# A change to a kernel

A Trainium2 kernel in raw Bass. Each change is traced through the code before it is run; then its result is given, and at the end why.

## The inputs

From the reference program:

~~~python
D_MODEL = 1024
BATCH = 1
SEQ = 256
DEPTH = 2
CTX_LEN = 256
GRID_W = 64
EPS = 1e-6
NA_HEADS = 8
NA_HEAD_DIM = 64
NA_WIDTH = NA_HEADS * NA_HEAD_DIM
NA_WIN_ROWS = 8
NA_WIN_COLS = 16
ROPE_THETA = 10000.0
ROT_HALF = NA_HEAD_DIM // 2
HG_HEADS = 4
HG_KEY_DIM = 128
HG_VAL_DIM = 128
HG_KEY_WIDTH = HG_HEADS * HG_KEY_DIM
HG_VAL_WIDTH = HG_HEADS * HG_VAL_DIM
HG_CHUNK = 64
GATE_FLOOR = 1e-30
IN_WIDTH = 3 * NA_WIDTH + 3 * HG_KEY_WIDTH + 2 * HG_VAL_WIDTH + 2 * D_MODEL
N_EXPERTS = 16
N_GROUPS = 4
EXPERTS_PER_GROUP = N_EXPERTS // N_GROUPS
TOP_K = 2
EXPERT_FF = 512
MASK_VALUE = -1e9
kernel_name = "hybrid_na_hgrn2_grouped_moe_dit"
_drawn_inputs = setup_inputs
def setup_inputs(seed: int = 0) -> dict:
    key = jax.random.key(seed)
    ks = jax.random.split(key, 24)
    D = D_MODEL
    def nrm(k, shape, scale):
        return jax.random.normal(k, shape, jnp.float32) * scale
    return {
        'x': nrm(ks[0], (BATCH, SEQ, D), 1.0),
        'c': nrm(ks[1], (BATCH, D), 1.0),
        'ctx': nrm(ks[2], (BATCH, CTX_LEN, D), 1.0),
        'c_ctx': nrm(ks[3], (D,), 1.0),
        'w_ada': nrm(ks[4], (DEPTH, D, 6 * D), 0.5 * D ** -0.5),
        'b_ada': nrm(ks[5], (DEPTH, 6 * D), 0.02),
        'norm1_g': 1.0 + nrm(ks[6], (DEPTH, D), 0.02),
        'w_in': nrm(ks[7], (DEPTH, D, IN_WIDTH), D ** -0.5),
        'na_rel_bias': nrm(ks[8], (DEPTH, NA_HEADS, 2 * NA_WIN_ROWS - 1, 2 * NA_WIN_COLS - 1), 0.1),
        'hg_lower_fwd': nrm(ks[9], (DEPTH, HG_KEY_WIDTH), 0.1),
        'hg_lower_bwd': nrm(ks[10], (DEPTH, HG_KEY_WIDTH), 0.1),
        'hg_norm_g': 1.0 + nrm(ks[11], (DEPTH, HG_VAL_DIM), 0.02),
        'w_na_o': nrm(ks[12], (DEPTH, NA_WIDTH, D), NA_WIDTH ** -0.5),
        'w_hg_o': nrm(ks[13], (DEPTH, HG_VAL_WIDTH, D), HG_VAL_WIDTH ** -0.5),
        'w_out': nrm(ks[14], (DEPTH, D, D), D ** -0.5),
        'norm2_g': 1.0 + nrm(ks[15], (DEPTH, D), 0.02),
        'w_router': nrm(ks[16], (D, N_EXPERTS), D ** -0.5),
        'router_bias': nrm(ks[17], (N_EXPERTS,), 0.01),
        'w_gate': nrm(ks[18], (DEPTH, N_EXPERTS, D, EXPERT_FF), D ** -0.5),
        'w_up': nrm(ks[19], (DEPTH, N_EXPERTS, D, EXPERT_FF), D ** -0.5),
        'w_down': nrm(ks[20], (DEPTH, N_EXPERTS, EXPERT_FF, D), EXPERT_FF ** -0.5),
        'final_g': 1.0 + nrm(ks[21], (D,), 0.02),
    }
def setup_inputs(seed=0):
    import zlib
    import numpy as np
    out = dict(_drawn_inputs(seed))
    spreads = {}
    factors = {'norm1_g': 3.862,
     'na_rel_bias': 6.673,
     'hg_lower_fwd': 5.843,
     'hg_lower_bwd': 8.0,
     'hg_norm_g': 4.19,
     'final_g': 7.61,
     'norm2_g': 3.032}
    for name, (base, spread) in spreads.items():
        noise = np.random.default_rng([zlib.crc32(name.encode()), seed]).standard_normal(out[name].shape)
        drawn = base * np.exp(spread * noise) if base else spread * noise
        out[name] = __import__('jax').numpy.asarray(drawn.astype(out[name].dtype))
    for name, factor in factors.items():
        out[name] = (out[name] * factor).astype(out[name].dtype)
    return out
~~~

## The kernel

This version passes the check below. Parts that the changes do not touch are left out, as marked.

~~~python
import itertools
import numpy as np
import concourse.bass as bass
from concourse import mybir
from contextlib import ExitStack
D = 1024
SEG = 256
TOK = 2 * SEG
DEPTH = 2
P = 128
KT = D // P
GRID_W = 64
# ... lines 13 to 17 left out
N_EXPERTS = 16
# ... lines 19 to 21 left out
SLOTS = 4
# ... lines 23 to 42 left out
C_IDENT, C_ONES, C_ROT, C_COS, C_SIN, C_WMUL, C_WNEG, C_IOTA, C_BEFORE = 0, 128, 256, 384, 640, 896, 960, 1024, 1152
C_N = 1280
def build(nc, A, out, stop=99):
    f32, f32r, u8, i32 = mybir.dt.float32, mybir.dt.float32r, mybir.dt.uint8, mybir.dt.int32
    ALU, ACT, AX = mybir.AluOpType, mybir.ActivationFunctionType, mybir.AxisListType
    V, S, G, T = nc.vector, nc.scalar, nc.gpsimd, nc.tensor
    at = [(nc.sbuf_base + 31) // 32 * 32]
# ... lines 50 to 69 left out
    pick2 = fixed("pick2", [P, 8])
    pick_expert = fixed("pick_expert", [P, N_EXPERTS])
# ... lines 72 to 87 left out
    epsv = fixed("epsv", [P, 1])
    unused_std = scraps[:, 2:3]
# ... lines 90 to 95 left out
    ident = const[:, C_IDENT:C_IDENT + P]
# ... lines 97 to 217 left out
    GATE, UP, DOWN = range(3)
    LANE = ((5, 1), (0, 3), (2, 4))
    LANES = SLOTS + 2
    slab_at = [ring_at + 16 * KB * i for i in range(SLOTS)] + [A0 + 92 * KB, A0 + 76 * KB]
    assert slab_at[4] + 16 * KB <= nc.sbuf_usable_end
    FIRST, AGAIN = (6, 7, 0, 1, 2, 3, 4, 5, 8), tuple(range(LANES))
    LATE_ORDER = [(0, GATE), (0, UP)]
    for e in range(1, N_EXPERTS):
# ... lines 226 to 231 stand in the diff
    gap_slab = [fixed(f"gap_slab{i}", [P, SLOT], offset=A0 + (24, 44, 60)[i] * KB) for i in range(3)]
    square_late = fixed("square_late", [P, 2 * KT, SEG], offset=A0)
# ... lines 234 to 238 left out
    which = fixed("which", [P, 4, 2, N_EXPERTS], offset=A0 + 28 * KB)
# ... lines 240 to 251 left out
    token_table = nc.dram_tensor("token_table", (TOK, D), f32, kind="Internal").ap()
    skew_table = nc.dram_tensor("skew_table", (DEPTH, P, NA_HEADS * 8 * GRID_W), f32, kind="Internal").ap()
    expert_table = nc.dram_tensor("expert_table", (N_EXPERTS * DEALT, D), f32, kind="Internal").ap()
    names = """const_loaded vec_loaded x_loaded tables_loaded bias_loaded out_stored psum_ready side_ready blanks_ready cond_ready
        pick2_ready ada_row ada_mod
# ... lines 257 to 264 left out
        group_picked group_weighted hidden_ready upper_kept group_spread rstd_ready gated cols_kept hidden_kept lower_kept hi_kept lo_kept first_half_spent first_halves_there sums_turned early_rows late_rows
# ... lines 266 to 272 left out
    with ExitStack() as ctx:
        sem = {n: ctx.enter_context(nc.semaphore(n)) for n in names}
        slot_full = [ctx.enter_context(nc.semaphore(f"slot_full{i}")) for i in range(len(FIRST))]
# ... lines 276 to 280 left out
        def slot_of(key):
            return loads.index(key)
# ... lines 283 to 286 left out
        for l in range(DEPTH):
# ... lines 288 to 300 left out
            for ph, n in ((2 * l, N_EXPERTS), (2 * l + 1, (OVER_ROUNDS, 3)[l] * N_EXPERTS)):
# ... lines 302 to 304 left out
                keys = [("moe", ph, e, k) for e, k in (LATE_ORDER if ph == 2 else [(e, k) for e in range(n) for k in range(3)])]
                loads += keys
                turn = (None, tuple(range(SLOTS)), FIRST, AGAIN)[ph]
# ... lines 308 to 310 left out
        def full(key):
            n = slot_of(key)
            return slot_full[lane[n]], 16 * lane[:n + 1].count(lane[n])
        def loads_before(ph):
            b = slot_of(("moe", ph, 0, 0))
            counts = [lane[:b].count(i) for i in range(len(FIRST))]
# ... lines 317 to 365 left out
        spent_by = ((("gate_done", 1), ("up_done", 1), ("y_done", 2)),
# ... lines 367 to 369 left out
        def total(ph, i, name, e, k):
            per = signals[name]
            static = sum(worth(p, name) for p in range(max(1, ph // 2 * 2), ph)) + 4 * per + per * e + k
            return sem[name], (static if i is None else i * (4 * per) + static)
# ... lines 374 to 383 left out
        def close_phase(engine, who, ph):
            for name in signalled_by[ph // 2][who]:
                engine.wait_ge(*total(ph, None, name, phases[ph][1] - 1, signals[name]))
# ... lines 387 to 484 left out
        def dealt(x, k, half=None):
            y = x.rearrange("p (k c) -> p k c", k=k)
            return y if half is None else y[:, :, half * P // 2:(half + 1) * P // 2]
        def in_turn(x, k):
            return x.rearrange("p (c k) -> p k c", k=k)
        def halves(x, h):
# ... lines 491 to 493 left out
        def _(pe):
            def open_bank(key, who, side=False, at=None):
                if side and at is not None:
# ... lines 497 to 499 left out
                elif at is not None:
# ... lines 501 to 513 left out
                if in_bank[b] is not None:
# ... lines 515 to 523 left out
            pe.wait_ge(sem["const_loaded"], 16)
            pe.wait_ge(sem["cond_ready"], 1)
            def ada_rows(n, at=None, side=False):
                g, slabs = ada_group(n)
                first, last = n == slabs[0], n == slabs[-1]
                key = ("ada", g)
                pe.wait_ge(*full(ada_loads[n]))
                w = ada_place(n).rearrange("p (k n) -> p k n", k=KT)
                if first:
                    open_bank(key, "ada_row", at=at, side=side)
                elif side:
                    sides[0] += 1
                    ready[key] = (ready[key][0], sides[0], "side_ready")
                else:
                    jobs[0] += 1
                    ready[key] = (ready[key][0], jobs[0], "psum_ready")
                o = bank[ready[key][0]]
                a = COND_AT - 2 * slabs.index(n)
                for k in range(KT):
                    r = 32 * (k % 4)
                    mm = T.matmul(o[r:r + 32, :], cond[:, k, a:a + 32], w[:, k, :], start=(first and k < 4),
                                  stop=(last and k >= 4))
                mm.then_inc(sem["side_ready" if side else "psum_ready"], 1)
                if n >= len(front_slab):
                    slot_spent[slot_of(ada_loads[n])] = (sem["psum_ready"], jobs[0])
            def ada_turn(n, at=None, side=False):
# ... lines 550 to 552 left out
                if g == 0:
                    pe.wait_ge(sem["pick2_ready"], 2)
                for j in range(4):
                    mm = T.matmul(o[:, 8 * j:8 * j + 8], adarow[:, g % 2, j * P:(j + 1) * P], pick2[:],
# ... lines 557 to 566 left out
            def spread_rstd(count, lo):
# ... lines 568 to 572 left out
                for t in range(lo // P, 4):
                    mm = T.matmul(o[:, t * P:(t + 1) * P], token_rstd[:, t:t + 1].to_broadcast([P, P]), ident, start=True, stop=True)
                mm.then_inc(sem["psum_ready"], 1)
            def tokens_by_halves(l, s, who, hi, lo, there=None):
                outs = [open_bank(("in", l, s, t), who) for t in range(4)]
                for k in range(KT):
                    key, _, w_low, w_high = near_row(l, s, k)
                    pe.wait_ge(sem["way_high"], way_no(l, s, k))
                    for x, name in ((hi, "tile_high"), (lo, "tile_low")):
                        if there is not None:
                            pe.wait_ge(sem[name], there + k + 1)
                        for t, o in enumerate(outs):
                            mm = T.matmul(o[:, :], x(k, t), w_high[:], start=(k == 0 and x is hi), stop=False)
# ... lines 586 to 592 left out
            def features_by_halves(l, s, who, hi, lo, there=None, first=0, beside=None):
# ... lines 594 to 596 left out
                for k in range(KT):
                    key, _, w_low, w_high = near_row(l, s, k)
                    pe.wait_ge(sem["way_high"], way_no(l, s, k))
                    for x, name in ((hi, "tile_high"), (lo, "tile_low")):
                        if there is not None:
                            pe.wait_ge(sem[name], there + k + 1)
                        for c, o in enumerate(outs):
                            mm = T.matmul(o[:, first:TOK], w_high[:, c * P:(c + 1) * P], x(k), start=(k == 0 and x is hi),
# ... lines 605 to 619 left out
            for l in range(DEPTH):
                if stop <= 10 * l + 1:
                    break
                lo = 0 if l == 0 else SEG
# ... lines 624 to 632 stand in the diff
                        if k == 0:
                            ada_rows(1, 2, side=True)
                            ada_rows(3, 2, side=True)
# ... lines 636 to 739 left out
                if l == 0:
                    ada_rows(4)
                    ada_rows(5)
# ... lines 743 to 884 left out
                def x_as_rows(half):
                    for t in range(2):
# ... lines 887 to 889 left out
                        for j in range(4):
                            mm = T.matmul(bank[b][:, j * P:(j + 1) * P], xT[:, 4 * half + j, SEG + t * P:SEG + (t + 1) * P],
                                          ident, start=(j == 0), stop=False)
# ... lines 893 to 895 left out
                if l == 1:
                    pe.wait_ge(sem["pick2_ready"], 4)
# ... lines 898 to 911 left out
                if l == 0:
                    pe.wait_ge(sem["pick2_ready"], 3)
# ... lines 914 to 1037 left out
                def join_tokens():
# ... lines 1039 to 1056 left out
                    def spread_segments():
# ... lines 1058 to 1060 left out
                        for sg in range(2):
                            pe.wait_ge(sem["rstd_found"], stds_before(2) + sg + 1)
                            for t in range(2 * sg, 2 * sg + 2):
                                mm = T.matmul(o[:, t * P:(t + 1) * P], token_rstd[:, t:t + 1].to_broadcast([P, P]), ident,
# ... lines 1065 to 1071 left out
                    for t in range(4):
# ... lines 1073 to 1077 left out
                        for d in range(KT):
                            c = d % 2 * SEG + t % 2 * P
                            mm = T.transpose(bank[t // 2 * 4 + d // 2][:, c:c + P], tok_rows[0][:, t, d * P:(d + 1) * P], ident)
# ... lines 1081 to 1084 left out
                def experts(ph):
# ... lines 1086 to 1093 left out
                    def turn_pick(i, e):
                        pe.wait_ge(*total(ph, i, "spread_ready", e - 1, 1))
                        for t in tiles:
                            mm = T.transpose(bank[4][:, t * P:(t + 1) * P], pickw[:, e % 2, t, :], ident)
                        mm.then_inc(sem["pickw_turned"], 1)
                    def turn_rows(i, e):
                        for half in range(2):
                            pe.wait_ge(*total(ph, i, "rows_ready", e, half + 1))
                            for j in range(4):
                                d = 4 * half + j
                                mm = T.transpose(bank[2 + half][:, j * P:(j + 1) * P], picked_rows[:, d * P:(d + 1) * P],
                                                 ident)
# ... lines 1106 to 1153 left out
                    def expert(i, e, last):
# ... lines 1155 to 1162 left out
                        for j in range(4):
                            mm = T.transpose(bank[5][:, j * P:(j + 1) * P], acts[:, j * P:(j + 1) * P], ident)
# ... lines 1165 to 1189 left out
                def narrow_experts(ph):
                    filled = loads_before(ph)
                    def weights(i, e, g):
                        m = LATE_ORDER.index((e, g)) if ph == 2 else 3 * e + g
                        turn = FIRST if ph == 2 else AGAIN
                        at = turn[m % len(turn)]
# ... lines 1196 to 1202 stand in the diff
                        for k in parts:
                            d = 2 * (e % 4) + k
# ... lines 1205 to 1209 left out
                    def turn_pairs(i, e):
                        pe.wait_ge(*total(ph, i, "group_weighted", e + 3, 1))
                        for pair in range(2):
                            for n, t in enumerate(tiles):
                                mm = T.transpose(bank[2][:, pair * SEG + n * P:pair * SEG + (n + 1) * P],
                                                 pickw4[:, t, pair * P:(pair + 1) * P], ident)
                        mm.then_inc(sem["pairs_turned"], 4)
                    def into_hidden(i, e, n):
                        pe.wait_ge(*total(ph, i, "cols_kept", e - e % 4 + 3, 1))
                        gate, up = weights(i, e, 0), weights(i, e, 1)
# ... lines 1220 to 1225 stand in the diff
                            if ph == 2 and e == 0 and k == KT // 2 - 1:
                                mm.then_inc(sem["first_half_spent"], 1)
                        mm.then_inc(sem["hidden_done"], 1)
                    def turn_hidden(i, e):
                        pe.wait_ge(*total(ph, i, "hidden_ready", e, 1))
                        pe.wait_ge(*total(ph, i, "hidden_kept", e - 1, 1))
                        if i is not None:
                            T.transpose(bank[1][:, 3 * P:4 * P], ident, ident)
                        for j in range(4):
                            mm = T.transpose(bank[1][:, j * 64:(j + 1) * 64], hidden[64:128, j * P:(j + 1) * P],
                                             ident[64:128, 64:128])
# ... lines 1237 to 1247 left out
                    def scatter(i, e, n, last=False, halves=(0, 1)):
                        pe.wait_ge(*total(ph, i, "group_spread", e - e % 4 + 3, 1))
                        for half in halves:
                            pe.wait_ge(*total(ph, i, "hi_kept", e, half + 1))
                            for t in range(2):
                                w = 512 // len(pair_hi[half])
                                for c, part in enumerate(pair_hi[half]):
                                    T.matmul(bank[4 + 2 * half + t][:, c * w:(c + 1) * w], spread4[:, n, e % 4 // 2, t * P:(t + 1) * P],
                                             part[:], start=False, stop=False)
# ... lines 1257 to 1265 left out
                        elif halves[-1] == 1:
                            mm.then_inc(sem["pairs_scattered"], 2)
                    open_phase(pe, "pe", ph)
                    if ph % 2 == 0:
# ... lines 1270 to 1274 left out
                        for e in range(N_EXPERTS):
# ... lines 1276 to 1284 left out
                            if e > 2:
                                p = e - 3 - (e - 3) % 2
                                scatter(None, p, p // 4 % 2, halves=((e - 3) % 2,))
# ... lines 1288 to 1293 left out
                        scatter(None, N_EXPERTS - 4, 1, halves=(1,))
# ... lines 1295 to 1312 left out
                else:
                    scatter = narrow_experts(2)
                pe.wait_ge(sem["crowd_ready"], l + 1)
                crowded = pe.value_load(crowd_int[0:1, 0:1])
                with pe.If(crowded > dealt_first[l]):
# ... lines 1318 to 1320 left out
                    else:
                        scatter(None, N_EXPERTS - 2, 1)
                        close_phase(pe, "pe", 2)
                        narrow_experts(3)
                        for n in range(4):
                            T.matmul(bank[4 + n][:, 0:64], ones[0:64, :], ident[0:64, 64:128], start=False, stop=True)\
                             .then_inc(sem["sums_done"], 1)
                with pe.Else():
                    if l == 1:
                        scatter(None, N_EXPERTS - 2, 1, last=True)
                        close_phase(pe, "pe", 2)
                    skip_phase(pe, "pe", 2 * l + 1)
                for ph in ((1,), (2, 3))[l]:
                    for m in range(3 * phases[ph][1]):
                        e, kind = LATE_ORDER[m] if ph == 2 else (m // 3, m % 3)
                        name, k = spent_by[l][kind]
                        slot_spent[slot_of(("moe", ph, 0, 0)) + m] = total(ph, None, name, e, k)
                if l == 0:
# ... lines 1339 to 1342 left out
                    continue
            if stop > 30:
                idle_products(bank[0][:, 0:SEG], 4)
                for b in range(4):
                    pe.wait_ge(sem["early_rows"], b // 2 + 1)
                    pe.wait_ge(sem["late_rows"], b // 2 + 1)
                    for k in range(2):
                        for t in range(2):
                            mm = T.transpose(bank[b][:, k * SEG + t * P:k * SEG + (t + 1) * P],
                                             y_rows[:, t, (2 * b + k) * P:(2 * b + k + 1) * P], ident)
                    mm.then_inc(sem["sums_turned"], 1)
        @block.sync
        def _(sp):
            sp.dma_start(vec[:], A["vec"]).then_inc(sem["vec_loaded"], 16)
            sp.dma_start(xT[:], A["xT"].rearrange("(k p) n -> p k n", p=P)).then_inc(sem["x_loaded"], 16)
            sp.dma_start(const[:], A["const"]).then_inc(sem["const_loaded"], 16)
# ... lines 1359 to 1366 left out
            def fill(n):
                src, k = source(loads[n])
                sp.dma_start(ring[:, lane[n], :].rearrange("p (k n) -> p k n", k=k), src)\
                    .then_inc(slot_full[lane[n]], 16)
            flat = [A[w].rearrange("l e (p k) n -> (l e) p k n", p=P) for w in ("w_gate", "w_up", "w_down")]
            by_pairs = A["w_down"].rearrange("l e (h p j) n -> (l e) p h j n", h=2, j=2)
            def fill_first(m, part=None):
                at, (e, kind) = FIRST[m % len(FIRST)], LATE_ORDER[m]
                k = (KT, KT, 4)[kind]
                ks = slice(0, k) if part is None else slice(part * k // 2, (part + 1) * k // 2)
                there = sem["first_halves_there"] if part == 0 else slot_full[at]
                sp.dma_start(narrow_slab[at][:].rearrange("p (k n) -> p k n", k=k)[:, ks, :], flat[kind][N_EXPERTS + e][:, ks, :])\
                    .then_inc(there, 16)
            def fill_front(n):
                sp.dma_start(front_slab[n][:].rearrange("p (k n) -> p k n", k=KT), source(ada_loads[n])[0])\
                    .then_inc(slot_full[FRONT_LANE + n], 16)
# ... lines 1383 to 1395 left out
            for l in range(DEPTH):
# ... lines 1397 to 1401 left out
                while n < gap_loads:
# ... lines 1403 to 1416 left out
                    if loads[n] == ("in", 1, 11):
                        sp.wait_ge(sem["og_ready"], 8)
                        for m in range(2):
                            fill_first(m)
# ... lines 1421 to 1425 left out
                def fill_expert(m, expert):
# ... lines 1427 to 1429 left out
                    sp.dma_start(to.rearrange("p (k n) -> p k n", k=k), src).then_inc(slot_full[s], 16)
                def fill_spent(ph, i, e, m):
                    name, k = spent_by[l][(m - (SLOTS, LANES)[l]) % 3]
                    sp.wait_ge(*total(ph, i, name, e + (m - (SLOTS, LANES)[l]) // 3, k))
                def fill_slab(e, kind):
                    to, (there, _) = expert_slab(e, kind)
                    if kind == DOWN:
                        sp.dma_start(to[:].rearrange("p (h j n) -> p h j n", h=2, j=2), by_pairs[e]).then_inc(there, 16)
                    else:
                        sp.dma_start(to[:].rearrange("p (k n) -> p k n", k=KT), flat[kind][e]).then_inc(there, 16)
# ... lines 1440 to 1446 left out
                if l == 0:
# ... lines 1448 to 1452 left out
                    for e, kind in ((0, GATE), (0, UP), (1, GATE), (0, DOWN), (1, UP), (1, DOWN)):
                        i = LANE[kind][e]
                        if (e, kind) == (0, DOWN):
                            fill_gap(10)
                        if (e, kind) == (1, UP):
# ... lines 1458 to 1465 left out
                        elif i == LANE[GATE][0]:
# ... lines 1467 to 1470 left out
                        fill_slab(e, kind)
                    def refill(e, kind, over, count):
                        if e + 2 < N_EXPERTS:
                            sp.wait_ge(sem[over], count)
                            fill_slab(e + 2, kind)
                    first_after = {lane[slot_of(("in", 1, s))]: slot_of(("in", 1, s)) for s in (3, 4, 5, 6)}
                    first_lane = lane[slot_of(("in", 1, 3))]
                    for e in range(-1, N_EXPERTS):
                        if e + 1 < N_EXPERTS:
                            refill(e + 1, GATE, "up_over", e + 2)
                            refill(e + 1, UP, "up_over", e + 2)
                        if e >= 0:
                            refill(e, DOWN, "down_over", 2 * e + 2)
# ... lines 1484 to 1490 left out
                    for i in range(SLOTS):
                        if i != first_lane:
                            sp.sem_inc(slot_full[i], 16)
                else:
                    for m in range(2, 3 * N_EXPERTS):
                        at = FIRST[m % len(FIRST)]
                        if m >= len(FIRST):
                            if m == AT_HALF[0]:
                                sp.wait_ge(sem["first_half_spent"], 1)
                                for early in AT_HALF:
                                    fill_first(early, 0)
                            e, kind = LATE_ORDER[m - len(FIRST)]
                            name, k = spent_by[l][kind]
# ... lines 1504 to 1508 left out
                        elif at == FIRST[-1]:
                            sp.wait_ge(sem["h_ready"], KT * 4)
# ... lines 1511 to 1516 stand in the diff
                with sp.If(crowded > dealt_first[l]):
                    if l == 0:
                        for i in range(SLOTS):
                            sp.wait_ge(slot_full[i], 16 * loads_before(1)[i])
# ... lines 1521 to 1532 left out
                with sp.Else():
                    for i in range((SLOTS, LANES)[l]):
                        sp.wait_ge(slot_full[i], 16 * loads_before(2 * l + 1)[i])
                        sp.sem_inc(slot_full[i], 16 * 3 * phases[2 * l + 1][1] // (SLOTS, LANES)[l])
                        if l == 0 and i == first_lane:
                            sp.sem_inc(slot_full[i], 16)
# ... lines 1539 to 1544 left out
            if stop <= 30:
                for i in range(LANES):
                    sp.wait_ge(slot_full[i], 16 * lane[:n].count(i))
# ... lines 1548 to 1556 left out
        def _(act):
# ... lines 1558 to 1570 left out
            def norm(key, count, lo, tail, ahead=None):
                act.wait_ge(sem["blanks_ready"], 2)
                S.activation(unused_std[:], epsv[:], ACT.Sqrt)
# ... lines 1574 to 1587 left out
            def finish_norm(key, count, lo):
# ... lines 1589 to 1591 left out
                S.activation(token_std[:, lo // P:4], result(key)[:, lo // P:4], ACT.Sqrt, scale=1.0 / D, bias=epsv[:, 0:1])\
# ... lines 1593 to 1606 left out
            def head_std(l, h, lo):
                act.wait_ge(*is_ready(("oms", l, h)))
                S.activation(std_of(l, h), result(("oms", l, h))[:, lo:TOK], ACT.Sqrt, scale=1.0 / P,
                             bias=epsv[:, 0:1]).then_inc(sem["hg_std"], 1)
# ... lines 1611 to 1613 left out
            for l in range(DEPTH):
# ... lines 1615 to 1947 left out
                def join_tokens():
                    for t in range(4):
                        if t == 3:
                            S.activation(unused_std[:], epsv[:], ACT.Sqrt)
# ... lines 1952 to 1962 left out
                def segment_std(sg):
# ... lines 1964 to 1966 left out
                    S.activation(token_std[:, 2 * sg:2 * sg + 2], result(key)[:, 0:2], ACT.Sqrt, scale=1.0 / D,
                                 bias=epsv[:, 0:1]).then_inc(sem["norm_std"], 1)
                def experts(ph):
                    filled = loads_before(ph)[0]
                    def split_high(i, e, g):
                        m = 3 * e + g
                        s = m % SLOTS
                        full_at = 16 * (filled + m // SLOTS + 1)
                        act.wait_ge(slot_full[s], full_at if i is None else i * 48 + full_at)
# ... lines 1976 to 2024 left out
                def narrow_experts(ph):
                    def keep_cols(i, e, n, b):
                        act.wait_ge(*total(ph, i, "cols_gathered", e, 1))
                        act.wait_ge(*total(ph, i, "hidden_done", e - e % 4 - (5 if i is None else 1), 1))
                        S.activation(picked[:, n, 2 * (e % 4):2 * (e % 4) + 2, :].rearrange("p k c -> p (k c)"),
                                     bank[b][:, :], ACT.Copy).then_inc(sem["cols_kept"], 1)
                    def keep_gated(i, e):
# ... lines 2032 to 2041 stand in the diff
                                a = slice(half * 512 + c * w, half * 512 + (c + 1) * w)
                                op = S.activation(part[:], y_pair[:, (e // 2) % 2, a], ACT.Copy,
                                                  scale=pair_weight[:, n, e % 4 // 2:e % 4 // 2 + 1])
                            op.then_inc(sem["hi_kept"], 1)
# ... lines 2046 to 2050 left out
                    if ph % 2 == 0:
# ... lines 2052 to 2055 left out
                        for e in range(N_EXPERTS):
                            keep_gated(None, e)
                            if e + 4 < N_EXPERTS:
                                keep_cols(None, e + 4, (e // 4 + 1) % 2, 2)
# ... lines 2060 to 2066 stand in the diff
                        for e in range(4):
                            keep_gated(i, e)
                            keep_hidden(i, e)
                            if e % 2 == 1:
                                keep_high(i, e - 1, 0)
# ... lines 2072 to 2079 stand in the diff
                    if l == 0:
                        act.wait_ge(sem["rows_back"], 16)
# ... lines 2082 to 2094 stand in the diff
                        .then_inc(sem["square_ready"], 1)
                act.wait_ge(sem["square_added"], sums_before(4) + 1)
                S.activation(row_stds, row_sums, ACT.Sqrt, scale=1.0 / D, bias=epsv[:, 0:1]).then_inc(sem["norm_std"], 1)
# ... lines 2098 to 2109 left out
        def _(pool):
            for l in range(DEPTH):
# ... lines 2112 to 2114 left out
                def decays(hp, unit, u):
# ... lines 2116 to 2122 left out
                    stays, moves = halves(x[:, 0, 0:na, :], h), halves(x[:, 1, 0:na, :], h)
                    for way, (p, off) in enumerate(((pf, 1), (pb, 0))):
                        left, right = halves(p[:, r, off:off + SEG], h)
# ... lines 2126 to 2137 left out
                if l:
                    continue
# ... lines 2140 to 2169 left out
        def _(dve):
# ... lines 2171 to 2176 left out
            V.memset(epsv[:], EPS).then_inc(sem["blanks_ready"], 1)
            V.memset(chosen_and_blank[:, 4, :], 0.0).then_inc(sem["blanks_ready"], 1)
            V.memset(first_index[:], 0).then_inc(sem["blanks_ready"], 1)
            V.memset(router[:, :, N_EXPERTS:32], 0.0).then_inc(sem["pick2_ready"], 1)
# ... lines 2181 to 2188 left out
            V.tensor_tensor(lowtmp[:, 4], lowtmp[:, 1], lowtmp[:, 3], ALU.mult)
            link(V.tensor_tensor(lowtmp[:, 5], lowtmp[:, 2], lowtmp[:, 3], ALU.mult))
            V.tensor_tensor(lower[:, :, 0], lowtmp[:, 4], lowtmp[:, 4], ALU.subtract)
# ... lines 2192 to 2201 stand in the diff
                every = slice(slabs[0], slabs[-1] + 1, step)
                dve.wait_ge(*is_ready(("adaT", g)))
# ... lines 2204 to 2217 left out
            def add_square(count, k, lo):
                if k == 0:
                    return
                dve.wait_ge(sem["square_ready"], squares_before(count) + k + 1)
                if k > 1:
                    dve.wait_ge(sem["square_added"], sums_before(count) + k - 1)
                V.tensor_tensor(square_sum[:, lo:TOK], square[:, 0, lo:TOK] if k == 1 else square_sum[:, lo:TOK],
                                square[:, k % 2, lo:TOK], ALU.add).then_inc(sem["square_added"], 1)
            def invert(count, lo):
                dve.wait_ge(sem["norm_std"], stds_before(count) + 1)
                V.reciprocal(token_rstd[:, lo // P:4], token_std[:, lo // P:4]).then_inc(sem["rstd_found"], 1)
            def norm(count, lo, behind=None):
                dve.wait_ge(*is_ready(("rstd", count)))
                rstd = result(("rstd", count))
                for k in range(KT):
# ... lines 2233 to 2237 left out
                     .then_inc(sem["normed_ready"], 1)
                    if count == 0 and k == 5:
# ... lines 2240 to 2253 stand in the diff
                    a = slice(sg * SEG, (sg + 1) * SEG)
                    op = V.scalar_tensor_tensor(xT[:, d, a], key_bank[:, a], mod[:, l, at_gate + d, 1 - sg:2 - sg],
                                                xT[:, d, a], ALU.mult, ALU.add)
                return op
            for l in range(DEPTH):
# ... lines 2259 to 2336 left out
                def factors(hp, unit, u, d):
# ... lines 2338 to 2346 left out
                    if unit - 1 <= LEVELS:
# ... lines 2348 to 2355 left out
                        else:
                            for way, to in enumerate(halves(stays, h)):
                                V.tensor_tensor(to, to, halves((kf, kb)[way][:, r, :], h)[way], ALU.mult)
# ... lines 2359 to 2373 left out
                def collect(hp, unit, u):
                    lev = unit - 1
                    for h in range(2):
                        if lev > LEVELS:
# ... lines 2378 to 2380 left out
                            continue
# ... lines 2382 to 2555 left out
                if l:
                    op.then_inc(sem["pick2_ready"], 1)
# ... lines 2558 to 2788 left out
                def narrow_experts(ph):
# ... lines 2790 to 2813 left out
                    def weigh_slots(n):
                        V.tensor_scalar(spread4[:, n].rearrange("p a c -> p (a c)"), bank[2][:, :], 0.0, None, ALU.not_equal)
                        V.tensor_reduce(pair_weight[:, n, :], bank[2][:, :].rearrange("p (a c) -> p a c", a=2), AX.X, ALU.add)\
                         .then_inc(sem["group_spread"], 4)
                    def keep_high(i, e, n, half):
                        dve.wait_ge(*total(ph, i, ("lower_kept", "upper_kept")[half], e + 1, 1))
                        w = 512 // len(pair_hi[half])
                        for c, part in enumerate(pair_hi[half]):
                            a = slice(half * 512 + c * w, half * 512 + (c + 1) * w)
                            op = V.tensor_scalar(part[:], y_pair[:, (e // 2) % 2, a], pair_weight[:, n, e % 4 // 2:e % 4 // 2 + 1],
                                                 None, ALU.mult)
                        op.then_inc(sem["hi_kept"], 1)
                    def keep_low(i, e, n, halves=(0, 1)):
                        for half in halves:
                            dve.wait_ge(*total(ph, i, "hi_kept", e, half + 1))
                            w = 512 // len(pair_hi[half])
                            for c, part in enumerate(pair_hi[half]):
                                a = slice(half * 512 + c * w, half * 512 + (c + 1) * w)
                                op = V.scalar_tensor_tensor(pair_lo[:, (e // 2) % 2, a], y_pair[:, (e // 2) % 2, a],
                                                            pair_weight[:, n, e % 4 // 2:e % 4 // 2 + 1], part[:].bitcast(f32),
                                                            ALU.mult, ALU.subtract)
                            op.then_inc(sem["lo_kept"], 1)
                    def keep_spread(i, e, n):
                        dve.wait_ge(*total(ph, i, "pairs_turned", e + 3, 1))
                        dve.wait_ge(*total(ph, i, "pairs_scattered", e - (5 if i is None else 1), 1))
# ... lines 2839 to 2843 left out
                    def keep_y(i, e, halves=(0, 1)):
# ... lines 2845 to 2847 left out
                        if 0 in halves:
                            V.tensor_tensor(y_pair[r:r + 64, (e // 2) % 2, 0:512], bank[3][0:64, :], gain_rows[0:64, 0:512],
                                            ALU.mult).then_inc(sem["lower_kept"], 1)
                        if 1 in halves:
# ... lines 2852 to 2854 left out
                    if ph % 2 == 0:
# ... lines 2856 to 2869 left out
                                keep_low(None, e - 2, (e - 2) // 4 % 2)
                        dve.wait_ge(*total(ph, None, "pairs_scattered", N_EXPERTS - 3, 1))
                        keep_y(None, N_EXPERTS - 1, (0,))
# ... lines 2873 to 2879 stand in the diff
                        pick_group(i, 0, False)
                        keep_spread(i, 0, 0)
                        for e in range(4):
# ... lines 2883 to 2888 left out
                else:
                    narrow_experts(2)
                    close_phase(dve, "dve", 2)
                crowded = dve.value_load(crowd_int[0:1, 0:1])
                with dve.If(crowded > dealt_first[l]):
# ... lines 2894 to 2907 left out
                    else:
                        narrow_experts(3)
# ... lines 2910 to 2959 left out
def kernel(**inputs):
# ... lines 2961 to 2987 left out
    aps = {n: nc.dram_tensor(f"in_{n}", x.shape, _mybir.dt.from_np(x.dtype), kind="ExternalInput").ap()
           for n, x in arrays.items()}
    out = nc.dram_tensor("out_yT", (D, SEG), _mybir.dt.float32, kind="ExternalOutput").ap()
# ... lines 2991 to 2993 left out
~~~

## The check

Each version is built for the chip and then run in the instruction-level simulator with its race detector on. The run must end, and the outputs must be finite and agree with the reference within bounds. A version can fail by a data race, a semaphore race, a deadlock, NaN or inf, wrong values, a read of memory that it has not written, or a refusal by the build. The simulator fills memory that was never written with NaN and refuses most reads of bytes that still belong to an earlier tile.

## Change 1, to the kernel above

~~~diff
--- before.py
+++ after.py
@@ -226,6 +226,7 @@
         LATE_ORDER += [(e, GATE), (e, UP), (e - 1, DOWN)]
     LATE_ORDER += [(N_EXPERTS - 1, DOWN)]
     AT_HALF = (len(FIRST), len(FIRST) + 1)
+    HALVED = (N_EXPERTS - 1,)
     narrow_at = slab_at[:SLOTS] + [B0, hT_at, A0 + 16 * KB, B0 + 16 * KB, xT_at]
     narrow_slab = [fixed(f"narrow_slab{i}", [P, SLOT], offset=narrow_at[i]) for i in range(len(FIRST))]
     slab = [fixed(f"slab{i}", [P, SLOT], offset=slab_at[i]) for i in range(LANES)]
@@ -624,9 +625,9 @@
                 segs = segs_of[l]
                 if l == 0:
                     mean_square(("ms", l, 0), 0, 0)
+                    ada_rows(0, 2)
                     spread_rstd(0, 0)
-                    for n in (0, 2):
-                        ada_rows(n, 2)
+                    ada_rows(2, 2)
                     ada_turn(2, 3)
                     turns[0] += 2
                     def later_front(k):
@@ -1196,7 +1197,10 @@
                         full_at = 16 * (filled[at] + m // len(turn) + 1)
                         if ph == 2 and m in AT_HALF:
                             pe.wait_ge(sem["first_halves_there"], 32)
-                        pe.wait_ge(slot_full[at], full_at if i is None else i * 32 + full_at)
+                        if ph == 2 and e in HALVED and g != DOWN:
+                            pe.wait_ge(sem["first_halves_there"], 32 * (HALVED.index(e) + 2))
+                        else:
+                            pe.wait_ge(slot_full[at], full_at if i is None else i * 32 + full_at)
                         return narrow_slab[at][:].rearrange("p (k n) -> p k n", k=(KT, KT, 4)[g])
                     def gather_cols(i, e, b, parts=(0, 1)):
                         pe.wait_ge(*total(ph, i, "group_picked", e - e % 4 + 3, 1))
@@ -1220,6 +1224,11 @@
                         pe.wait_ge(*total(ph, i, "hidden_ready", e - 1, 1))
                         pe.wait_ge(*total(ph, i, "gated", e - 1, 1))
                         for k in range(KT):
+                            if ph == 2 and e in HALVED and k == KT // 2:
+                                for g in (GATE, UP):
+                                    m = LATE_ORDER.index((e, g))
+                                    at = FIRST[m % len(FIRST)]
+                                    pe.wait_ge(slot_full[at], 16 * (filled[at] + m // len(FIRST) + 1))
                             x = picked[:, n, k, (e % 4) * 64:(e % 4 + 1) * 64]
                             T.matmul(bank[0][0:64, :], x, gate[:, k, :], start=(k == 0), stop=(k == KT - 1))
                             mm = T.matmul(bank[0][64:128, :], x, up[:, k, :], start=(k == 0), stop=(k == KT - 1))
@@ -1511,6 +1520,17 @@
                             sp.wait_ge(*is_ready(("x_rows", 0)))
                         else:
                             sp.wait_ge(*is_ready(("rows", 1, 3, 1)))
+                        late, part = LATE_ORDER[m]
+                        if late in HALVED and part == GATE:
+                            continue
+                        if late in HALVED and part == UP:
+                            e, kind = LATE_ORDER[m - 1 - len(FIRST)]
+                            name, k = spent_by[l][kind]
+                            sp.wait_ge(*total(2, None, name, e, k))
+                            for half in range(2):
+                                fill_first(m - 1, half)
+                                fill_first(m, half)
+                            continue
                         fill_first(m, 1 if m in AT_HALF else None)
                 sp.wait_ge(sem["crowd_ready"], l + 1)
                 crowded = sp.value_load(crowd_int[0:1, 0:1])
@@ -2032,10 +2052,10 @@
                         act.wait_ge(*total(ph, i, "hidden_done", e, 1))
                         act.wait_ge(*total(ph, i, "hidden_ready", e - 1, 1))
                         S.activation(gated[64:128, :], bank[0][0:64, :], ACT.Silu).then_inc(sem["gated"], 1)
-                    def keep_high(i, e, n):
+                    def keep_high(i, e, n, halves=(0, 1)):
                         act.wait_ge(*total(ph, i, "group_spread", e - e % 4 + 3, 1))
                         act.wait_ge(*total(ph, i, "pairs_scattered", e - 1, 1))
-                        for half in range(2):
+                        for half in halves:
                             act.wait_ge(*total(ph, i, ("lower_kept", "upper_kept")[half], e + 1, 1))
                             w = 512 // len(pair_hi[half])
                             for c, part in enumerate(pair_hi[half]):
@@ -2060,7 +2080,7 @@
                             keep_hidden(None, e)
                             if e and e % 2 == 0:
                                 keep_high(None, e - 2, (e - 2) // 4 % 2)
-                        return
+                        return keep_high
                     with act.Fori(0, phases[ph][1] // 4) as i:
                         for c in range(4):
                             keep_cols(i, c, 0, 2)
@@ -2072,8 +2092,7 @@
                 if l == 0:
                     dealt_experts()
                 else:
-                    narrow_experts(2)
-                    close_phase(act, "act", 2)
+                    keep_high = narrow_experts(2)
                 act.wait_ge(sem["crowd_ready"], l + 1)
                 crowded = act.value_load(crowd_int[0:1, 0:1])
                 with act.If(crowded > dealt_first[l]):
@@ -2082,13 +2101,19 @@
                         S.activation(hrow_hi[:], hrow_back[:], ACT.Copy).then_inc(sem["back_hi"], 1)
                         experts(1)
                     else:
+                        keep_high(None, N_EXPERTS - 2, 1, (1,))
+                        close_phase(act, "act", 2)
                         narrow_experts(3)
+                        S.activation(unused_std[:], epsv[:], ACT.Sqrt)
                 with act.Else():
+                    if l == 1:
+                        S.activation(unused_std[:], epsv[:], ACT.Sqrt)
+                        keep_high(None, N_EXPERTS - 2, 1, (1,))
+                        close_phase(act, "act", 2)
                     skip_phase(act, "act", 2 * l + 1)
                 if l == 0:
                     join_tokens()
             if stop > 30:
-                S.activation(unused_std[:], epsv[:], ACT.Sqrt)
                 for n in range(4):
                     act.wait_ge(sem["sums_done"], n + 1)
                     S.activation(y_rows[:, n % 2, n // 2 * 512:(n // 2 + 1) * 512], bank[4 + n][:, :], ACT.Square, accum_out=row_squares[:, n:n + 1])\
@@ -2192,10 +2217,6 @@
             link(V.tensor_tensor(lowtmp[:, 6], lowtmp[:, 4], lowtmp[:, 5], ALU.add))
             link(V.tensor_tensor(lower[:, :, 1], lowtmp[:, 6], lowtmp[:, 4], ALU.subtract))
             link(V.tensor_scalar(upper[:], lower[:], -1.0, 1.0, ALU.mult, ALU.add))
-            dve.wait_ge(sem["const_loaded"], 16)
-            by_row = ident.rearrange("p (j c) -> p c j", c=32)
-            V.tensor_reduce(pick2[:], by_row[:, 0:8, :], AX.X, ALU.add).then_inc(sem["pick2_ready"], 1)
-            V.tensor_reduce(pick_expert[:], by_row[:, 0:N_EXPERTS, :], AX.X, ALU.add).then_inc(sem["pick2_ready"], 1)
             def ada_mod(n):
                 g, slabs = ada_group(n)
                 size, step = len(slabs), slabs[1] - slabs[0]
@@ -2240,14 +2261,17 @@
                         ada_mod(3)
                     if behind and k:
                         behind(k - 1)
+            for k in range(KT):
+                add_square(0, k, 0)
+            invert(0, 0)
             dve.wait_ge(sem["const_loaded"], 16)
+            by_row = ident.rearrange("p (j c) -> p c j", c=32)
+            V.tensor_reduce(pick2[:], by_row[:, 0:8, :], AX.X, ALU.add).then_inc(sem["pick2_ready"], 1)
+            V.tensor_reduce(pick_expert[:], by_row[:, 0:N_EXPERTS, :], AX.X, ALU.add).then_inc(sem["pick2_ready"], 1)
             link(V.tensor_tensor(numbered[:], ident, iota, ALU.mult))
             link(V.tensor_reduce(tokid[:, 0:1], numbered[:], AX.X, ALU.add))
             for t in range(1, 4):
                 V.tensor_scalar(tokid[:, t:t + 1], tokid[:, 0:1], float(t * P), None, ALU.add)
-            for k in range(KT):
-                add_square(0, k, 0)
-            invert(0, 0)
             ada_mod(2)
             def add_scaled(key_bank, l, d, at_gate, lo):
                 for sg in range(1 if lo else 0, 2):
@@ -2873,7 +2897,6 @@
                         keep_high(None, N_EXPERTS - 2, 1, 0)
                         keep_y(None, N_EXPERTS - 1, (1,))
                         keep_low(None, N_EXPERTS - 2, 1, (0,))
-                        keep_high(None, N_EXPERTS - 2, 1, 1)
                         keep_low(None, N_EXPERTS - 2, 1, (1,))
                         return
                     with dve.Fori(0, phases[ph][1] // 4) as i:
~~~

### Trace

1. The diff, in order.
   - `HALVED = (15,)` is a new Python tuple.
   - PE front: `ada_rows(0, 2)` moves ahead of `spread_rstd(0, 0)`. It touches bank 2, `psum_ready` and the job count.
   - PE `weights`: for expert 15's gate and up, `first_halves_there` replaces the `slot_full` wait.
   - PE `into_hidden`: `slot_full` waits at k = 4.
   - SP: the two slabs of expert 15 are loaded as four half DMAs.
   - ACT `keep_high` gains `halves` and is returned. Half 1 of experts 14/15 is now done on ACT inside both branches, with `close_phase` moved after it.
   - ACT: the `unused_std` Sqrt moves into the branches.
   - DVE: the `pick2` and `pick_expert` reductions move behind the squares and `invert`. The `tokid` work follows them.
   - DVE: `keep_high(None, 14, 1, 1)` is removed.

2. Indices of `HALVED`. `LATE_ORDER` starts (0,G), (0,U), then adds (e,G), (e,U), (e-1,D) for each e, so (e,G) is at 3e-1. Expert 15 has G at 44, U at 45; (14,D) is 46 and (15,D) is 47. With nine lanes, 44 % 9 = 8 gives FIRST[8] = lane 8, and 45 % 9 = 0 gives lane 6. The earlier users are m = 35, (12,G), and m = 36, (12,U).

3. Is a slab refilled before PE has finished with it? At m = 44 SP passes its usual wait section and continues. At m = 45 the usual section concerns `LATE_ORDER[36]`, and the added lines take `LATE_ORDER[m - 1 - len(FIRST)]` = entry 35 and wait on its `total(2, ...)`. The exact wait in lines 1504-1508 is left out, but m = 45 goes through the section that serves every m >= 9. Both predecessors are covered. The `part` taken from `LATE_ORDER[m]` is a local kind and disturbs nothing.

4. Count of `first_halves_there`. The `AT_HALF` loads m = 9 and 10 give 16 + 16 = 32. Then `fill_first(44, 0)` gives 48 and `fill_first(45, 0)` gives 64. PE waits for `32 * (0 + 2)` = 64, the full total, so no partial DMA can satisfy it. Can the later 32 leak into the wait for 32 at m = 9 or 10? They are issued only after expert 12's products, which follow that wait on PE. Each full value names all increments up to it.

5. The second halves. `fill_first(m, 1)` writes `ks` = 4..7 and increments `slot_full[at]`. PE waits at k == 4 for `filled + m // 9 + 1`: for m = 44, 4 + 1 = 5 fills (8, 17, 26, 35, 44); for m = 45, 5 + 1 = 6 fills (0, 9, 18, 27, 36, 45). Both agree with one `slot_full` increment per m. For k = 0..3 PE reads only slices 0..3, written by the part 0 DMAs. Lane 6 or 8 gets no other increment from part 0, since `there` selects the other semaphore. The local names `g`, `m`, `at` in `into_hidden` overwrite nothing its printed lines read. In phase 3 the tests on `ph == 2` keep the old path.

6. Could the later loads stall? m = 44 now waits until SP reaches m = 45, which needs expert 12's up slab spent. PE reads gate and up in the same `into_hidden`, long before expert 15. Nothing in expert 12 needs m = 44. No cycle.

7. PE front. `ada_rows(0, 2)` opens bank 2 and takes one job; `spread_rstd` takes the next; `ada_rows(2, 2)` does `jobs[0] += 1` and rewrites `ready[key]`. Matmuls complete in issue order, so `psum_ready` follows the job numbers. The group in bank 2 stays open while `spread_rstd` issues `start=True`. Does that clear bank 2's bits? Only if `o` were bank 2. The zero region is one bank by the Trainium skill on PSUM. The bank choice lies in lines left out; `turns[0] += 2` after placements at 2 and 3 shows the rotation stepping over these two, which fits the mean square and rstd taking 0 and 1. The order of rotated openings is unchanged.

8. Does the new front order form a cycle? `spread_rstd` needs `rstd_found`, which DVE raises in `invert`, after `square_ready` from ACT. None of these waits for `ada_rows(2)`. `ada_turn(2, 3)` needs `pick2_ready` >= 2. DVE raises it right after `invert`, before `ada_mod(2)`, the first DVE wait on the turned result. The three early values keep their order: `router` memset 1, `pick2` 2, `pick_expert` 3. `const_loaded` is still awaited before `ident` is read. `numbered` and the `tokid` links remain in order, after that wait.

9. ACT's half 1. Operands are as in its existing use: SBUF `y_pair`, a [P,1] `pair_weight` scale, `pair_hi[1]` out. Is the old `pair_hi[1]` still being read? PE's scatter of 12/13 is covered by `pairs_scattered` for e = 13. DVE's `keep_low(None, 12, ...)` stands before `keep_y(None, 15, (1,))` on the DVE queue, whose completion raises `upper_kept`, and ACT waits for that at e + 1 = 15. Vector queues are strict FIFO by the Trainium skill on PSUM.

10. Can `hi_kept` be raised by two engines in either order? DVE issues half 0's `keep_high`, then `keep_y` half 1 with `upper_kept`. ACT waits for the latter before its increment. So the value for (14, 1) always comes from DVE and (14, 2) always from ACT. DVE's `keep_low` half 1 and PE's scatter wait for `half + 1` = 2 and see ACT's data.

11. Deadlock through the branch: ACT must first pass `crowd_ready` and the value load, while DVE sits in `keep_low` waiting for ACT. If DVE raised `crowd_ready` after the phase, this would hang. After `narrow_experts(2)` and `close_phase`, DVE goes directly to `dve.value_load(crowd_int...)`, with no write printed between, so the value exists before. PE too takes its branch before `scatter(None, 14, 1)`, and the passing DVE ran `keep_low` independently of it. The increment itself is in lines left out; its placement before the phase is what the printed order implies.

12. The moved `close_phase`: it stands after the ACT work in both branches and before `narrow_experts(3)` or `skip_phase`. DVE's own close waits at most for `hi_kept`, which ACT provides without needing DVE's close. In phase 3, DVE's rewrites of `y_pair` and `pair_weight` come after its own `keep_low` half 1, which has waited for ACT.

13. Sqrt priming: both paths at l = 1 issue it before the tail's Square, into the same `unused_std`, reading `epsv`. ACT's following Copy is a filler function in every set by the Trainium skill on ScalarE. The numbers do not depend on it. At l = 0 nothing names `keep_high` in either branch.

14. Weighing: the half loads count out exactly, the moved reductions keep their semaphore values, and the shared `hi_kept` is ordered by `upper_kept`. The riskiest new access is ACT's write of `pair_hi[1]` inside the branch, closed by `total(ph, i, ("lower_kept", "upper_kept")[half], e + 1, 1)` together with `pairs_scattered`. The remaining doubt is the unseen place of `crowd_ready`. A pass is the forecast.

Verdict before the run: it passes the check (chance of passing: 85 in 100).

### Result

The version passed the check. It also gave the right result on a Trainium2 chip.

## Why change 1 passed

A near version failed with a semaphore race:

~~~text
SemaphoreRace: PE (I-8979) waits for semaphore $199 first_halves_there >= 64, which can be met by SP (I-10266) (incremented it to 48), SP (I-10267) (incremented it to 64) and also by SP (I-10275) (incremented it to 80), SP (I-10276) (incremented it to 96): on hardware the wait may pass after either.
~~~

From that version to this one (the hunks that bear on the fault; 5 others are left out):

~~~diff
--- before.py
+++ after.py
@@ -227,5 +227,5 @@
     LATE_ORDER += [(N_EXPERTS - 1, DOWN)]
     AT_HALF = (len(FIRST), len(FIRST) + 1)
-    HALVED = (N_EXPERTS - 2, N_EXPERTS - 1)
+    HALVED = (N_EXPERTS - 1,)
     narrow_at = slab_at[:SLOTS] + [B0, hT_at, A0 + 16 * KB, B0 + 16 * KB, xT_at]
     narrow_slab = [fixed(f"narrow_slab{i}", [P, SLOT], offset=narrow_at[i]) for i in range(len(FIRST))]
~~~

The weak place is the shared semaphore `first_halves_there`. Its increments reach 32 for the `AT_HALF` loads, then 48 and 64 for expert 15's gate and up. PE waits for `32 * (HALVED.index(e) + 2)`, which is 64, and `HALVED = (N_EXPERTS - 1,)` means that nothing raises it further.

The earlier wait for 32 is also safe. SP issues the pair only after the `spent_by` waits for entries 35 and 36 of `LATE_ORDER`, expert 12's gate and up. PE signals those after its waits for entries 9 and 10, which are expert 3's up and expert 2's down.

The near version had `HALVED = (N_EXPERTS - 2, N_EXPERTS - 1)`. Expert 14's wait for 64 was meant for the increments to 48 and 64. Expert 15's pair, to 80 and 96, still waited only on expert 12's slabs, so nothing ordered it after PE's wait for expert 14 or after the increments to 48 and 64. The message names exactly these four increments.

The rule comes from the message: a wait must not be open to a later, unordered increment. The Trainium skill on DMA supports it: DMAs in flight on one semaphore can fill each other's count.

ACT's new half of `hi_kept` is ordered after DVE's by its wait on `upper_kept`.

The trace in hindsight. The forecast was right. Step 4 decided it: 64 is the last value, and the wait for 32 precedes expert 12's products. The recount agrees: entries 44 and 45, earlier users 35 and 36, five and six fills, increments to 48 and 64. Step 4 did not ask what a second halved expert would do, which is where the near version raced.

Step 3 rested on the left-out refill waits, step 7 on the unseen bank choice, step 9 partly on the unprinted part of the DVE loop, and step 11 on the unseen place of the `crowd_ready` increment. The pass settles, for the checked inputs, the doubts about the bank of `spread_rstd` and a hang at `crowd_ready`. The printed result does not say which branch ran.

To carry over. When split DMA loads share one counting semaphore, check for each wait that the next group's increments are ordered after that wait or after the increments that it counts; a slab-reuse wait on an earlier expert does not order them after a later expert's wait or after the increments which that wait counts.
